# A change to a kernel

A Trainium2 kernel in raw Bass for eight cores. Each change is traced through the code before it is run; then its result is given, and at the end why.

## The inputs

From the reference program:

~~~python
D_MODEL = 4096
BATCH = 4
SEQ = 2048
DEPTH = 1
ATTN_WIDTH = D_MODEL // 2
CONV_WIDTH = D_MODEL - ATTN_WIDTH
MIX_WIDTH = ATTN_WIDTH + CONV_WIDTH
HEAD_DIM = 128
V_HEAD_DIM = 2 * HEAD_DIM
N_DIFF_HEADS = ATTN_WIDTH // V_HEAD_DIM
CONV_GROUP = 128
N_CONV_GROUPS = CONV_WIDTH // CONV_GROUP
CONV_TAPS = 31
ROPE_THETA = 500000.0
ROPE_DIM = HEAD_DIM // 4
D_FF = -(-8 * D_MODEL // (3 * 256)) * 256
Q_BLOCK = 128
Q_COLS = N_DIFF_HEADS * 2 * HEAD_DIM
K_COLS = N_DIFF_HEADS * 2 * HEAD_DIM
V_COLS = N_DIFF_HEADS * V_HEAD_DIM
GLU_COLS = 2 * CONV_WIDTH
N_IN = Q_COLS + K_COLS + V_COLS + GLU_COLS
DEEPNORM_ALPHA = (2 * DEPTH) ** 0.25
DEEPNORM_BETA = (8 * DEPTH) ** -0.25
LN_EPS = 1e-5
MAX_POS_OFFSET = 1024
kernel_name = 'hybrid_diffattn_conformer_deepnorm'
def setup_inputs(seed: int = 0) -> dict:
    key = jax.random.key(seed)
    ks = jax.random.split(key, 24)
    f32 = jnp.float32
    L, D, F = DEPTH, D_MODEL, D_FF
    def nrm(k, shape, scale):
        return jax.random.normal(k, shape, f32) * scale
    x = nrm(ks[0], (BATCH, SEQ, D), 1.0)
    offset = jax.random.randint(ks[1], (BATCH, 1), 0, MAX_POS_OFFSET, dtype=jnp.int32)
    positions = offset + jnp.arange(SEQ, dtype=jnp.int32)[None, :]
    w_in = nrm(ks[2], (L, D, N_IN), D ** -0.5)
    b_glu = nrm(ks[3], (L, GLU_COLS), 0.02)
    conv_w = nrm(ks[4], (L, CONV_TAPS, CONV_WIDTH), CONV_TAPS ** -0.5)
    conv_b = nrm(ks[5], (L, CONV_WIDTH), 0.02)
    conv_ln_g = 1.0 + nrm(ks[6], (L, CONV_WIDTH), 0.02)
    conv_ln_b = nrm(ks[7], (L, CONV_WIDTH), 0.02)
    lam_q1 = nrm(ks[8], (L, HEAD_DIM), 0.1)
    lam_k1 = nrm(ks[9], (L, HEAD_DIM), 0.1)
    lam_q2 = nrm(ks[10], (L, HEAD_DIM), 0.1)
    lam_k2 = nrm(ks[11], (L, HEAD_DIM), 0.1)
    subln_g = 1.0 + nrm(ks[12], (L, V_HEAD_DIM), 0.02)
    w_o = nrm(ks[13], (L, MIX_WIDTH, D), MIX_WIDTH ** -0.5 * DEEPNORM_BETA)
    ln1_g = 1.0 + nrm(ks[14], (L, D), 0.02)
    ln1_b = nrm(ks[15], (L, D), 0.02)
    w_gate = nrm(ks[16], (L, D, F), D ** -0.5)
    w_up = nrm(ks[17], (L, D, F), D ** -0.5)
    w_down = nrm(ks[18], (L, F, D), F ** -0.5 * DEEPNORM_BETA)
    ln2_g = 1.0 + nrm(ks[19], (L, D), 0.02)
    ln2_b = nrm(ks[20], (L, D), 0.02)
    return {'x': x, 'positions': positions, 'w_in': w_in, 'b_glu': b_glu,
            'conv_w': conv_w, 'conv_b': conv_b, 'conv_ln_g': conv_ln_g, 'conv_ln_b': conv_ln_b,
            'lam_q1': lam_q1, 'lam_k1': lam_k1, 'lam_q2': lam_q2, 'lam_k2': lam_k2,
            'subln_g': subln_g, 'w_o': w_o, 'ln1_g': ln1_g, 'ln1_b': ln1_b,
            'w_gate': w_gate, 'w_up': w_up, 'w_down': w_down, 'ln2_g': ln2_g, 'ln2_b': ln2_b}
~~~

## The kernel

This version passes the check below. Parts that the changes do not touch are left out, as marked.

~~~python
import itertools
import math
import numpy as np
import concourse.bass as bass
import concourse.mybir as mybir
from concourse.bass_utils import run_bass_kernel_spmd
F32 = mybir.dt.float32
BF16 = mybir.dt.bfloat16
I32 = mybir.dt.int32
AF = mybir.ActivationFunctionType
ALU = mybir.AluOpType
AX = mybir.AxisListType
D = 4096
S = 2048
B = 4
TA = 1088
TB = S - TA
# ... lines 18 to 24 stand in the diff
SM_SCALE = 128.0 ** -0.5
NEG = -1.0e30
W_Q = 0
W_K = 16
W_V = 32
W_A = 48
W_G = 64
W_O = 80
# ... lines 33 to 39 stand in the diff
C_CLNG = C_CONVB + 16
C_CLNB = C_CLNG + 16
C_LN1G = C_CLNB + 16
C_LN1B = C_LN1G + 32
C_LN2G = C_LN1B + 32
C_LN2B = C_LN2G + 32
C_INVF = C_LN2B + 32
# ... lines 47 to 52 left out
class Buf:
    __slots__ = ("name", "writer", "readers", "sem", "cnt", "tw", "tr", "we")
    def __init__(self, name):
        self.name = name
        self.writer = None
        self.readers = []
# ... lines 59 to 63 left out
class SemPool:
# ... lines 65 to 70 left out
    def get(self):
        if self.i == len(self.sems):
            self.sems.append(self.nc.alloc_semaphore(name=f"s{self.i}"))
        s = self.sems[self.i]
        self.i += 1
        return s
COMPUTE = ("pe", "act", "dve", "pool")
class Prog:
    def __init__(self, nc, pool):
# ... lines 80 to 83 left out
        self.esem = {e: pool.get() for e in COMPUTE}
        self.ecnt = {e: 0 for e in COMPUTE}
        self.waited = {e: {} for e in self.eng}
# ... lines 87 to 89 left out
        self.dq = {}
        self.nid = 0
    def buf(self, name, dma=False):
        b = Buf(f"{name}#{self.nid}")
        self.nid += 1
        if dma:
            b.sem = self.sempool.get()
            self.dmabufs.append(b)
        return b
    def _waits(self, eng, toks):
# ... lines 100 to 104 left out
        for t in toks:
            if t is None:
                continue
            key, sem, val, src = t
# ... lines 109 to 132 left out
    def ready(self, reads, writes, eng="pe"):
# ... lines 134 to 139 left out
    def _time(self, eng, reads, writes, cost):
        t0 = max(self.clock[eng], self.ready(reads, writes, eng))
        t1 = t0 + cost
# ... lines 143 to 149 left out
    def op(self, eng, fn, reads=(), writes=(), cost=0.2):
        toks = self._deps(reads, writes)
        waits = self._waits(eng, toks)
        self.ecnt[eng] += 1
        tok = ("e_" + eng, self.esem[eng], self.ecnt[eng], eng)
        self.q[eng].append((waits, [fn], (self.esem[eng], 1)))
        self._time(eng, reads, writes, cost)
        self._update(tok, reads, writes)
# ... lines 158 to 166 left out
    def dma(self, queue, fns, reads, writes, owner, nbytes=0, extra=()):
        toks = self._deps(reads, writes) + list(extra)
        waits = self._waits(queue, toks)
        owner.cnt += 16 * len(fns)
        tok = ("d_" + owner.name, owner.sem, owner.cnt, "dma")
        self.q[queue].append((waits, list(fns), (owner.sem, 16)))
        t0 = max(self.clock[queue], self.ready(reads, writes, queue))
        self.clock[queue] = t0 + 0.1 * len(fns)
        if queue == "pool":
# ... lines 176 to 183 stand in the diff
        for b in writes:
            b.tw = t1
            b.tr = 0.0
            b.we = "dma"
        self._update(tok, reads, writes)
    def barrier(self):
        toks = self.snapshot()
        for e in self.eng:
            self.pending[e] = list(toks)
    def fence(self, targets, toks=None):
        toks = self.snapshot() if toks is None else toks
        for e in targets:
            self.pending[e] = self.pending[e] + list(toks)
    def replay(self, name, e):
        for waits, fns, inc in self.q[name]:
            for sem, val in waits:
                e.wait_ge(sem, val)
            for fn in fns:
                ins = fn(e)
                ins.then_inc(inc[0], inc[1])
        for sem, val in self._waits(name, []):
            e.wait_ge(sem, val)
def mmc(n):
    return max(64.0, n / 2.4 + 2.5) * 1e-3
def dvc(n):
    return (150.0 + 1.042 * n) * 1e-3
def acc_(n):
    return (190.0 + 0.834 * n) * 1e-3
class Mem:
# ... lines 213 to 217 left out
    def at(self, name, shape, dt, off):
        n = int(np.prod(shape[1:])) * (2 if dt == BF16 else 4)
        assert off + n <= self.top, (self.tag, name, off, n, self.top)
        return self.nc.alloc_sbuf_tensor_at(self.tag + name, list(shape), dt, offset=off), (off + n + 31) // 32 * 32
    def new(self, name, shape, dt):
        t, self.cur = self.at(name, shape, dt, self.cur)
        return t
def build_variant(nc, P, env, kind):
    tag = "ab"[kind]
    T = TB if kind else TA
    XN = XB0 if kind else TA
    XO = TA - XB0 if kind else 0
    Q0 = TA if kind else 0
    KEYS = S if kind else TA
    G = T // 2
# ... lines 233 to 239 stand in the diff
    IDENT = M.new("ident", [128, 128], BF16)
    MASK = M.new("mask", [128, 128], BF16)
    ONESF = M.new("onesf", [128, 128], F32)
    ONESC = M.new("onesc", [128, 128], BF16)
    G8 = M.new("g8", [128, 256], F32)
    LAMC = M.new("lamc", [128, 2], F32)
    AG1 = M.new("ag1", [128, 32], F32)
    AB1 = M.new("ab1", [128, 32], F32)
    EPSC = M.new("epsc", [128, 1], F32)
    SETb = P.buf("setup")
    KR = [CSTb, SETb]
    SLOT0 = M.cur
    SL = [M.at(f"sl{i}", [128, 4096], BF16, SLOT0 + 8192 * i)[0] for i in range(8)]
    SLh = [[P.buf(f"sl{i}{h}", dma=True) for h in range(2)] for i in range(8)]
# ... lines 254 to 259 stand in the diff
    BKb = [P.buf(f"bk{i}") for i in range(8)]
    class Ring:
        def __init__(self, ids):
            self.ids = list(ids)
            self.i = 0
        def peek(self):
            return self.ids[self.i % len(self.ids)]
        def next(self):
            r = self.ids[self.i % len(self.ids)]
            self.i += 1
            return r
    ringsl = Ring(range(4))
    ringgl = Ring(range(4, 8))
    def slot_half(s, half, widx, src_half=None):
        sh = half if src_half is None else src_half
        P.dma("pool", [lambda e: e.dma_start(out=SL[s][:, half * 2048:(half + 1) * 2048],
                                             in_=wst[widx * 128:(widx + 1) * 128, sh * 2048:(sh + 1) * 2048])],
              reads=[], writes=[SLh[s][half]], owner=SLh[s][half], nbytes=128 * 8192)
    def load_slot(widx, ring=ringsl):
        s = ring.next()
        for half in range(2):
            slot_half(s, half, widx)
        return s
# ... lines 283 to 324 left out
    up = [SLh[i][h] for i in range(4) for h in range(2)]
    def sop(eng, fn, reads=(), writes=(), cost=1.2):
        P.op(eng, fn, reads=[CSTb, TMPb, SCRb] + list(reads), writes=[SCRb, SETb] + up + list(writes), cost=cost)
# ... lines 328 to 376 left out
    class Job:
# ... lines 378 to 383 left out
        def part(self, k0, k1):
# ... lines 385 to 390 left out
            def fn(e):
                for kc in range(k0, k1):
                    ins = e.matmul(bk[0:self.rows, 0:self.n], lhsT=self.lhs(kc), rhs=self.rhs(kc), start=(kc == 0), stop=(kc == 31))
                return ins
            rd = [XTg[g] for g in range(k0 // 4, (k1 + 3) // 4)]
# ... lines 396 to 411 left out
    def splits(n, c0=0):
# ... lines 413 to 439 left out
        co, si = CO[:, x0:x0 + n], SI[:, x0:x0 + n]
# ... lines 441 to 453 left out
    def qk(wbase, o, dram, dlist, chunks, CO, SI, cb, scale, ring, first=None, part=None):
# ... lines 455 to 480 left out
    def vpanel(h, tiles, ring, kmaj=False):
        slots = [load_slot(W_V + 2 * h + k) for k in range(2)]
# ... lines 483 to 529 left out
    def glu(g, slots=None, done=()):
        if slots is None:
            slots = (load_slot(W_A + g, ringgl), load_slot(W_G + g, ringgl))
        for ci, (c0, n) in enumerate(gchunks):
# ... lines 534 to 552 left out
        for _ in range(4):
# ... lines 554 to 557 left out
        for ci, (c0, n) in enumerate(gchunks):
# ... lines 559 to 563 left out
        if sum(2 for _ in js) >= 8:
            break
    for _ in kmajor([j for q in js for j in q[2:]]):
        pass
    for g, ci, jg, ja in js:
        c0, n = gchunks[ci]
        glu_evac(g, c0, n, ja.bank, jg.bank)
    for g in range(2):
        for _ in glu(g, gs[g], pre_done[g]):
# ... lines 573 to 594 left out
        for _ in ogen:
# ... lines 596 to 602 left out
        for _ in glu(g):
            pump()
    ringp1.ids = [0, 1, 5, 6, 7] if kind else [0, 1]
# ... lines 606 to 616 left out
    SQ = [None] * 2
# ... lines 618 to 631 left out
    gview = lambda ap: ap.rearrange("p (c w) -> p c w", c=NCH)
    glslots = [SLh[i][h] for i in range(4, 8) for h in range(2)]
    def conv_ln():
        SB = [[2, 3], [6, 7]] if NCH == 2 else [[2], [4]]
        QB = [4, 5] if NCH == 2 else [3]
# ... lines 637 to 644 left out
            def fn(e):
                for c in range(NCH):
                    e.matmul(BK[sb[c]][:, 0:CW], lhsT=ONESC[:, :], rhs=CV[:, g, c * CW:(c + 1) * CW], start=(g == 0), stop=(g == 15))
                for c in range(NCH):
                    ins = e.matmul(BK[QB[c]][:, 0:CW], lhsT=ONESC[:, :], rhs=SQ[x][:, c * CW:(c + 1) * CW], start=(g == 0), stop=(g == 15))
                return ins
# ... lines 651 to 704 left out
    QTH = [p2.new(f"qth{i}", [128, 2, T], BF16) for i in range(2)]
    KTH = [p2.new(f"kth{i}", [128, 2, KEYS], BF16) for i in range(2)]
    VH = [p2.new(f"vh{i}", [128, NKT, 256], BF16) for i in range(2)]
    MST = [p2.new(f"mst{i}", [128, 2, T], BF16) for i in range(2)]
    ON = [p2.new(f"on{i}", [128, 256], BF16) for i in range(2)]
# ... lines 710 to 712 left out
    PT = [p2.new(f"pt{i}", [128, 4, 128], BF16) for i in range(2)]
# ... lines 714 to 716 left out
    PR_ = [p3.new(f"pr{i}", [128, 512], BF16) for i in range(NP_)]
# ... lines 718 to 729 left out
    BT, BO = 6, 7
# ... lines 731 to 757 left out
    class Step:
# ... lines 759 to 780 left out
                    def fn(e, m=m):
                        ins = e.matmul(BK[bk + m][0:nq, 0:w], lhsT=QTH[x][:, m, self.q0:self.q0 + nq], rhs=KTH[x][:, m, c0:c0 + w],
                                       start=True, stop=not diag)
                        if diag:
                            dw = self.kend - self.dk0
                            off = self.qs - self.dk0
                            ins = e.matmul(BK[bk + m][0:nq, self.dk0 - c0:self.kend - c0], lhsT=IDENT[:, off:off + nq], rhs=MASK[:, 0:dw],
                                           start=False, stop=True)
                        return ins
# ... lines 790 to 846 left out
        def tr(self, ci):
# ... lines 848 to 852 left out
            def emit():
                def fn(e):
                    for j in range(nj):
                        kw = min(128, w - 128 * j)
                        ins = e.matmul(BK[BT][0:kw, j * 128:j * 128 + nq], lhsT=PR_[pr][0:nq, j * 128:j * 128 + kw], rhs=IDENT[0:nq, 0:nq],
                                       start=True, stop=True)
                    return ins
                P.op("pe", fn, reads=rd, writes=wr, cost=nj * 0.081)
            return rd, wr, emit
        def trout(self, ci):
            nq = self.nq
            c0, w = self.chunks[ci]
# ... lines 865 to 869 left out
            src = BK[BT][0:kw, 0:nj * 128].rearrange("p (j q) -> p j q", j=nj)[:, :, 0:nq]
            P.op("act", lambda e: e.activation(out=PT[pt][0:kw, 0:nj, 0:nq], in_=src, func=AF.Copy),
                 reads=[BKb[BT]], writes=[PTb[pt]], cost=acc_(nj * nq))
        def pv(self, ci):
            x, nq = self.x, self.nq
            c0, w = self.chunks[ci]
# ... lines 876 to 879 left out
            rd, wr = [PTb[pt], VHb[x]], [BKb[BO]]
            def emit():
                def fn(e):
                    for j in range(nj):
                        kw = min(128, w - 128 * j)
                        ins = e.matmul(BK[BO][0:nq, 0:256], lhsT=PT[pt][0:kw, j, 0:nq], rhs=VH[x][0:kw, c0 // 128 + j, :],
                                       start=(ci == 0 and j == 0), stop=(lastc and j == nj - 1))
                    return ins
# ... lines 888 to 908 left out
        def ot(self):
            nq, y = self.nq, self.y
            rd, wr = [ONb[y]] + KR, [BKb[BT]]
            def emit():
                def fn(e):
                    for c in range(2):
                        ins = e.matmul(BK[BT][:, c * 128:c * 128 + nq], lhsT=ON[y][0:nq, c * 128:(c + 1) * 128], rhs=IDENT[0:nq, 0:nq],
                                       start=True, stop=True)
                    return ins
                P.op("pe", fn, reads=rd, writes=wr, cost=0.162)
            return rd, wr, emit
        def otout(self):
            nq, y, z = self.nq, self.y, self.h % 2
            src = BK[BT][:, 0:256].rearrange("p (c q) -> p c q", c=2)[:, :, 0:nq]
# ... lines 923 to 930 left out
    def attention():
# ... lines 932 to 941 left out
        while slot < len(work) or comb or trq or pvq or norm or otq or facs:
# ... lines 943 to 994 left out
                if n == 1 and len(comb) <= 4:
                    break
            if fa:
                for f in fa[1][2]:
                    f()
                comb += [(fa[0], c) for c in range(len(fa[0].chunks))]
# ... lines 1001 to 1010 stand in the diff
    xres_src = xto.rearrange("(c p) t -> p c t", p=128)
    def mix_load(half, gi, over=()):
# ... lines 1013 to 1020 stand in the diff
        s = None
        for dc in range(32):
            if dc % 2 == 0:
                s = ringsl.next()
            hh = dc % 2
            slot_half(s, hh, W_O + dc, half)
            if first:
                x = dc % 2
                P.dma("sp", [lambda e, x=x, dc=dc: e.dma_start(out=XR[x][:, :], in_=xres_src[:, dc, XO + tsl.start:XO + tsl.stop])], reads=[], writes=[XRb[x]], owner=XRb[x],
                      nbytes=512 * G)
            banks = [units.next() for _ in range(NCH)] if first else None
            u = None if first else units.next()
# ... lines 1033 to 1044 stand in the diff
                    cs = slice(c * CW, (c + 1) * CW)
                    P.op("dve", lambda e, x=x, cs=cs, out=out, dc=dc: e.scalar_tensor_tensor(out=ACC[:, dc, cs], in0=XR[x][:, cs], scalar=ALPHA, in1=out,
                                                                                      op0=ALU.mult, op1=ALU.add),
                         reads=[XRb[x]] + ob, writes=[ACCb[dc]], cost=dvc(CW))
# ... lines 1049 to 1055 stand in the diff
            self.bufs = [BKb[b] for b in banks]
            self.ap = PS[:, 512 * banks[0]:512 * (banks[-1] + 1)].rearrange("p (c w) -> p c w", c=NCH)[:, :, 0:CW]
        def mm(self, c):
            return BK[self.banks[c]][:, 0:CW]
    class Units:
        def __init__(self, groups):
            self.u = [Unit(g) for g in groups]
            self.i = 0
            self.pin = set()
        def next(self):
            while True:
                k = self.i % len(self.u)
                self.i += 1
                if k not in self.pin:
                    return self.u[k]
    def wo_pre():
        mix_load(1, 0, RTb + STGb + VSTb + [COSPb if kind else COSb])
        yield from wo_half(0, 1, ringp1, XRESP, XRESPb, True)
# ... lines 1074 to 1089 left out
    def weave(gen):
        for ms in gen:
# ... lines 1092 to 1110 left out
            rd, wr, emit = ms
# ... lines 1112 to 1122 left out
    if kind:
        while fill_step():
            pass
        ringp1.ids = list(range(8))
        for _ in vpanel(7, own_v, ringp1, kmaj=True):
            pass
        first = [load_slot(W_K + i) for i in range(4)]
        for _ in load_x(xtp, 1024):
            pass
        for _ in qk(W_K, 0, kts, KD[0], prev_k, COSP, SINP, COSPb, 1.0, ringp1, first):
            pass
        done.add(("pk", 0))
        ringp1.ids = [0, 1]
        fl[0] = itertools.chain(prev_items(), wo_pre())
        nxt[0] = None
    att_fence[0] = P.snapshot()
    P.fence(("act", "dve"), att_fence[0])
# ... lines 1140 to 1311 stand in the diff
    dr = lambda n, s, dt, kind: nc.dram_tensor(n, s, dt, kind=kind).ap()
    env = dict(
        wst=dr("wst", [NSLOT * 128, 4096], F32, "ExternalInput"),
        xto=dr("xto", [D, TA], F32, "ExternalInput"),
        xtp=dr("xtp", [D, XB0], F32, "ExternalInput"),
        posb=dr("posb", [128, S], I32, "ExternalInput"),
        cst=dr("cst", [128, NCST], F32, "ExternalInput"),
        tmp=dr("tmp", [128, NTMP], F32, "ExternalInput"),
        kind=dr("kind", [1, 16], I32, "ExternalInput"),
        yt=dr("yt", [D, TA], F32, "ExternalOutput"),
        qts=dr("qts", [2, 1024, TA], BF16, "Internal"),
# ... lines 1323 to 1328 stand in the diff
    pool = SemPool(nc)
    progs = []
    for kind in range(2):
        pool.rewind()
        P = Prog(nc, pool)
        build_variant(nc, P, env, kind)
        progs.append(P)
    flag = env["kind"]
# ... lines 1337 to 1343 left out
    with nc.Block() as block:
        @block.tensor
        def _(e):
            run(e, "pe")
        @block.scalar
        def _(e):
            run(e, "act")
        @block.vector
        def _(e):
            run(e, "dve")
        @block.gpsimd
        def _(e):
            run(e, "pool")
        @block.sync
        def _(e):
            run(e, "sp")
    return nc
def build_wstream(w_in, w_o, w_gate, w_up, w_down):
    wst = np.empty((NSLOT, 128, 4096), dtype=np.float32)
    def put_x(base, W, col0):
        Pn = W[:, col0:col0 + 256].reshape(32, 128, 256)
        for kq in range(2):
            wst[base + kq] = Pn[kq * 16:(kq + 1) * 16].transpose(1, 0, 2).reshape(128, 4096)
    def put_s(idx, W, cols):
        wst[idx] = W[:, cols].reshape(32, 128, 128).transpose(1, 0, 2).reshape(128, 4096)
# ... lines 1369 to 1376 left out
    for h in range(8):
        put_x(W_V + 2 * h, w_in, 4096 + 256 * h)
    for g in range(16):
        put_s(W_A + g, w_in, slice(6144 + 128 * g, 6144 + 128 * (g + 1)))
        put_s(W_G + g, w_in, slice(8192 + 128 * g, 8192 + 128 * (g + 1)))
    for dc in range(32):
        put_s(W_O + dc, w_o, slice(128 * dc, 128 * (dc + 1)))
# ... lines 1384 to 1390 stand in the diff
def prep_inputs(inp):
    g = lambda n: np.asarray(inp[n][0])
    x = np.asarray(inp["x"], dtype=np.float32)
    pos = np.asarray(inp["positions"]).astype(np.int32)
    wst = build_wstream(g("w_in"), g("w_o"), g("w_gate"), g("w_up"), g("w_down"))
    cst = np.zeros((128, NCST), dtype=np.float32)
    cst[:, C_BGLU:C_BGLU + 32] = col32(g("b_glu"))
    cst[:, C_CONVW:C_CONVW + 496] = g("conv_w").reshape(31, 16, 128).transpose(2, 1, 0).reshape(128, 496)
    for c, n, w in ((C_CONVB, "conv_b", 16), (C_CLNG, "conv_ln_g", 16), (C_CLNB, "conv_ln_b", 16), (C_LN1G, "ln1_g", 32), (C_LN1B, "ln1_b", 32),
                    (C_LN2G, "ln2_g", 32), (C_LN2B, "ln2_b", 32)):
# ... lines 1401 to 1406 left out
    for k, nm in enumerate(("lam_q1", "lam_k1", "lam_q2", "lam_k2")):
# ... lines 1408 to 1433 left out
~~~

## The check

Each version is built for the chip and then run in the instruction-level simulator with its race detector on. The run must end, and the outputs must be finite and agree with the reference within bounds. A version can fail by a data race, a semaphore race, a deadlock, NaN or inf, wrong values, a read of memory that it has not written, or a refusal by the build. The simulator fills memory that was never written with NaN and refuses most reads of bytes that still belong to an earlier tile. The race detector takes semaphore waits and drains, with what follows from them, as order. Queue order serves between TensorE's matmuls and transposes, except in the row-tile case below; on another engine it does not order a compute instruction's write after an earlier compute instruction's read, whatever the distance. It also counts as data races, when nothing orders them, two engines on one PSUM bank and 32-partition quadrant, reads included; two matmuls from different row tiles of one tiling mode into one bank and quadrant; and two Pool instructions in which different Q7 cores both read or both write the same 16 partitions, the cores being counted from each operand's start partition. A wait on an engine's compute instruction covers its earlier compute instructions. Most reads of SBUF or PSUM bytes last written under another tensor's name are refused, padding included.

## Change 1, to the kernel above

~~~diff
--- before.py
+++ after.py
@@ -18,7 +18,10 @@
 XB0 = 1024
 DFF = 11008
 NFB = DFF // 128
-FBG = 4
+KS = 4
+KL = 14
+NS = (NFB - KL) // KS
+NP1 = 5
 ALPHA = 2.0 ** 0.25
 LAMBDA_INIT = 0.8 - 0.6 * math.exp(0.0)
 EPS = 1e-5
@@ -33,7 +36,8 @@
 W_GT = 112
 W_UP = 112 + NFB
 W_DW = 112 + 2 * NFB
-NSLOT = 112 + 3 * NFB
+W_DL = W_DW + 4 * NS
+NSLOT = W_DL + 16
 C_BGLU = 0
 C_CONVW = C_BGLU + 32
 C_CONVB = C_CONVW + 16 * 31
@@ -176,8 +180,8 @@
             d = max(self.dq.get(queue, 0.0), t0) + nbytes / 315e3
             t1 = d + 2.0
         else:
-            d = max(self.dq.get(queue, 0.0), t0) + nbytes / 150e3
-            t1 = d + 5.0
+            d = max(self.dq.get(queue, 0.0), t0) + nbytes / 200e3
+            t1 = d + 3.0
         self.dq[queue] = d
         for b in reads:
             b.tr = max(b.tr, t1)
@@ -233,7 +237,7 @@
     NCH = 1 if G <= 512 else 2
     CW = G // NCH
     wst, xto, xtp, posb, cst, tmp, yt = (env[k] for k in ("wst", "xto", "xtp", "posb", "cst", "tmp", "yt"))
-    kts, qts, vsd, cvd, mts, PS = (env[k] for k in ("kts", "qts", "vsd", "cvd", "mts", "PS"))
+    kts, qts, vsd, cvd, mts, hsd, rsd, PS = (env[k] for k in ("kts", "qts", "vsd", "cvd", "mts", "hsd", "rsd", "PS"))
     M = Mem(nc, tag, (nc.sbuf_base + 63) // 64 * 64, nc.sbuf_top)
     CST = M.new("cst", [128, NCST], F32)
     CSTb = P.buf("cst", dma=True)
@@ -254,6 +258,7 @@
     XOFF = SLOT0 + 8 * 8192
     XSZ = max(32 * XN * 2, 32 * G * 4)
     ROFF = XOFF + XSZ
+    assert XOFF + 32 * T * 4 <= nc.sbuf_top and 32 * T * 4 <= XSZ + 64 * G * 2 + 8192
     XT, xe = M.at("xt", [128, 32, XN], BF16, XOFF)
     XTg = [P.buf(f"xt{k}", dma=True) for k in range(8)]
     BK = [PS[:, 512 * i:512 * (i + 1)] for i in range(8)]
@@ -1001,10 +1006,10 @@
             if cur and ci == len(st.chunks) - 1:
                 facs = (st, st.factors())
             slot += 1
-    MH, f0 = M.at("mh", [128, 32, G], BF16, ROFF)
+    HB = [M.at(f"hb{i}", [128, 32, G], BF16, ROFF + 64 * G * i)[0] for i in range(2)]
     ACC, _ = M.at("acc", [128, 32, G], F32, XOFF)
-    MHb = [P.buf(f"mh{k}") for k in range(32)]
-    MHd = P.buf("mhd", dma=True)
+    HBb = [[P.buf(f"hb{i}{k}") for k in range(32)] for i in range(2)]
+    MHd = [P.buf("mhd", dma=True) for _ in range(2)]
     ACCb = [P.buf(f"acc{i}") for i in range(32)]
     XRESPb = [P.buf("xresp", dma=True) for _ in range(2)]
     mpos = lambda kc: (kc - 16) % 32
@@ -1013,8 +1018,8 @@
         tsl = slice(gi * G, (gi + 1) * G)
         k0 = 16 * half
         rd = MTC[gi] if half else MTA
-        P.dma("sp", [lambda e, q=q: e.dma_start(out=MH[:, mpos(k0 + 4 * q):mpos(k0 + 4 * q) + 4, :], in_=mts[k0 + 4 * q:k0 + 4 * q + 4, :, tsl].rearrange("c p t -> p c t"))
-                     for q in range(4)], reads=rd, writes=[MHb[mpos(k)] for k in range(k0, k0 + 16)] + list(over), owner=MHd, nbytes=16 * 256 * G)
+        P.dma("sp", [lambda e, q=q: e.dma_start(out=HB[gi][:, mpos(k0 + 4 * q):mpos(k0 + 4 * q) + 4, :], in_=mts[k0 + 4 * q:k0 + 4 * q + 4, :, tsl].rearrange("c p t -> p c t"))
+                     for q in range(4)], reads=rd, writes=[HBb[gi][mpos(k)] for k in range(k0, k0 + 16)] + list(over), owner=MHd[gi], nbytes=16 * 256 * G)
     def wo_half(gi, half, units, XR, XRb, first):
         tsl = slice(gi * G, (gi + 1) * G)
         k0 = 16 * half
@@ -1033,12 +1038,12 @@
             for c in range(NCH):
                 out, ob = (BK[banks[c]][:, 0:CW], [BKb[banks[c]]]) if first else (u.mm(c), u.bufs)
                 for k1 in range(0, 16, 4):
-                    rd = [SLh[s][hh]] + [MHb[mpos(k0 + k)] for k in range(k1, k1 + 4)]
+                    rd = [SLh[s][hh]] + [HBb[gi][mpos(k0 + k)] for k in range(k1, k1 + 4)]
                     yield rd, ob
                     def fn(e, out=out, s=s, hh=hh, k1=k1, c=c):
                         for k in range(k1, k1 + 4):
                             ins = e.matmul(out, lhsT=SL[s][:, hh * 2048 + k * 128:hh * 2048 + (k + 1) * 128],
-                                           rhs=MH[:, mpos(k0 + k), c * CW:(c + 1) * CW], start=(k == 0), stop=(k == 15))
+                                           rhs=HB[gi][:, mpos(k0 + k), c * CW:(c + 1) * CW], start=(k == 0), stop=(k == 15))
                         return ins
                     P.op("pe", fn, reads=rd, writes=ob, cost=4 * mmc(CW))
                 if first:
@@ -1049,7 +1054,7 @@
             if not first:
                 a = gview(ACC[:, dc, :])
                 P.op("dve", lambda e, a=a, u=u: e.tensor_tensor(out=a, in0=a, in1=u.ap, op=ALU.add), reads=[ACCb[dc]] + u.bufs, writes=[ACCb[dc]], cost=dvc(G))
-                ln_accum(dc)
+                ln_accum(dc, ACC[:, dc, :], ACCb[dc])
     class Unit:
         def __init__(self, banks):
             self.banks = banks
@@ -1140,172 +1145,249 @@
     weave(attention())
     while fill_step():
         pass
-    ringsl.ids = list(range(8))
+    ringsl.ids = list(range(5))
     snap3 = P.snapshot()
-    XRES = [None] * 2
-    SQC = [None] * 2
-    OST = [None] * 2
-    HID = [None] * 2
+    S0 = SLOT0 + 5 * 8192
+    GB = (G * 4 + 31) // 32 * 32
+    f0 = S0
+    XRES, AST, SQC = [None] * 2, [None] * 2, [None] * 2
     for i in range(2):
-        HID[i], f0 = M.at(f"hid{i}", [128, FBG, G], BF16, f0)
         XRES[i], f0 = M.at(f"xres{i}", [128, G], F32, f0)
-        SQC[i], f0 = M.at(f"sqc{i}", [128, G], F32, f0)
-        OST[i], f0 = M.at(f"ost{i}", [128, G], F32, f0)
+        AST[i], f0 = M.at(f"ast{i}", [128, G], F32, f0)
     SUMV, f0 = M.at("sumv", [128, G], F32, f0)
     SQV, f0 = M.at("sqv", [128, G], F32, f0)
     LTMP, f0 = M.at("ltmp", [128, G], F32, f0)
-    HIDb = [P.buf("hid") for _ in range(2)]
+    HRB = KS * T * 2
+    HR0 = SLOT0 + 4 * 8192
+    RS0 = HR0 + 2 * HRB
+    E0 = RS0 + 2 * T * 4
+    assert f0 <= E0
+    HID = [None] * 2
+    for i in range(2):
+        SQC[i], E0 = M.at(f"sqc{i}", [128, G], F32, E0)
+        HID[i], E0 = M.at(f"hid{i}", [128, G], BF16, E0)
+    assert E0 <= SLOT0 + 8 * 8192
     XRESb = [P.buf("xres", dma=True) for _ in range(2)]
+    ASTb = [P.buf("ast", dma=True) for _ in range(2)]
     SQCb = [P.buf("sqc") for _ in range(2)]
-    OSTb = [P.buf("ost", dma=True) for _ in range(2)]
+    HIDb = [P.buf("hid", dma=True) for _ in range(2)]
     SUMVb, SQVb, LSTb = P.buf("sumv"), P.buf("sqv"), P.buf("lst")
     P.fence(("act", "dve", "sp", "pool"), snap3)
     UN = Units([[i] for i in range(8)] if NCH == 1 else [[2 * i, 2 * i + 1] for i in range(4)])
     GV = lambda t: gview(t[:, :])
-    def ln_accum(dc):
+    ln = dict(SUMV=SUMV, SQV=SQV, LTMP=LTMP, SQC=SQC, SUMVb=SUMVb, SQVb=SQVb, LSTb=LSTb, SQCb=SQCb)
+    def ln_accum(dc, A, Ab):
         x = dc % 2
+        SU, SV, SC = ln["SUMV"], ln["SQV"], ln["SQC"]
+        SUb, SVb, SCb = ln["SUMVb"], ln["SQVb"], ln["SQCb"]
         if dc == 0:
-            P.op("dve", lambda e: e.tensor_copy(out=SUMV[:, :], in_=ACC[:, 0, :]), reads=[ACCb[0]], writes=[SUMVb], cost=dvc(G / 2))
-            P.op("act", lambda e: e.activation(out=SQV[:, :], in_=ACC[:, 0, :], func=AF.Square), reads=[ACCb[0]], writes=[SQVb], cost=acc_(G))
+            P.op("dve", lambda e: e.tensor_copy(out=SU[:, :], in_=A), reads=[Ab], writes=[SUb], cost=dvc(G / 2))
+            P.op("act", lambda e: e.activation(out=SV[:, :], in_=A, func=AF.Square), reads=[Ab], writes=[SVb], cost=acc_(G))
         else:
-            P.op("dve", lambda e: e.tensor_tensor(out=SUMV[:, :], in0=SUMV[:, :], in1=ACC[:, dc, :], op=ALU.add), reads=[ACCb[dc], SUMVb], writes=[SUMVb], cost=dvc(G))
-            P.op("act", lambda e: e.activation(out=SQC[x][:, :], in_=ACC[:, dc, :], func=AF.Square), reads=[ACCb[dc]], writes=[SQCb[x]], cost=acc_(G))
-            P.op("dve", lambda e: e.tensor_tensor(out=SQV[:, :], in0=SQV[:, :], in1=SQC[x][:, :], op=ALU.add), reads=[SQCb[x], SQVb], writes=[SQVb], cost=dvc(G))
-    def ln_finish(us, uq):
-        P.op("act", lambda e: e.activation(out=GV(LTMP), in_=us.ap, func=AF.Square), reads=us.bufs, writes=[LSTb], cost=acc_(G))
-        P.op("dve", lambda e: e.tensor_tensor(out=GV(LTMP), in0=uq.ap, in1=GV(LTMP), op=ALU.subtract), reads=uq.bufs + [LSTb], writes=[LSTb], cost=dvc(G))
-        P.op("act", lambda e: e.activation(out=LTMP[:, :], in_=LTMP[:, :], func=AF.Sqrt, bias=EPSC[:, 0:1], scale=1.0), reads=[LSTb] + KR, writes=[LSTb], cost=acc_(G) + 1.4)
-        P.op("dve", lambda e: e.reciprocal(out=uq.ap, in_=GV(LTMP)), reads=[LSTb], writes=uq.bufs, cost=6.5e-3 * G)
-    def ln_mm(u, src, rd, start, stop):
+            P.op("dve", lambda e: e.tensor_tensor(out=SU[:, :], in0=SU[:, :], in1=A, op=ALU.add), reads=[Ab, SUb], writes=[SUb], cost=dvc(G))
+            P.op("act", lambda e: e.activation(out=SC[x][:, :], in_=A, func=AF.Square), reads=[Ab], writes=[SCb[x]], cost=acc_(G))
+            P.op("dve", lambda e: e.tensor_tensor(out=SV[:, :], in0=SV[:, :], in1=SC[x][:, :], op=ALU.add), reads=[SCb[x], SVb], writes=[SVb], cost=dvc(G))
+    def ln_mm(u, src, rd):
         def fn(e):
             for c in range(NCH):
-                ins = e.matmul(u.mm(c), lhsT=ONESF[:, :], rhs=src(c), start=start, stop=stop)
+                ins = e.matmul(u.mm(c), lhsT=ONESF[:, :], rhs=src[:, c * CW:(c + 1) * CW], start=True, stop=True)
             return ins
         P.op("pe", fn, reads=rd + KR, writes=u.bufs, cost=4 * mmc(G))
-    def ln_stats_acc():
+    def ln_stats():
         us, uq = UN.next(), UN.next()
-        ln_mm(us, lambda c: SUMV[:, c * CW:(c + 1) * CW], [SUMVb], True, True)
-        ln_mm(uq, lambda c: SQV[:, c * CW:(c + 1) * CW], [SQVb], True, True)
-        ln_finish(us, uq)
+        LT, LTb = ln["LTMP"], ln["LSTb"]
+        ln_mm(us, ln["SUMV"], [ln["SUMVb"]])
+        ln_mm(uq, ln["SQV"], [ln["SQVb"]])
+        P.op("act", lambda e: e.activation(out=GV(LT), in_=us.ap, func=AF.Square), reads=us.bufs, writes=[LTb], cost=acc_(G))
+        P.op("dve", lambda e: e.tensor_tensor(out=GV(LT), in0=uq.ap, in1=GV(LT), op=ALU.subtract), reads=uq.bufs + [LTb], writes=[LTb], cost=dvc(G))
+        P.op("act", lambda e: e.activation(out=LT[:, :], in_=LT[:, :], func=AF.Sqrt, bias=EPSC[:, 0:1], scale=1.0), reads=[LTb] + KR, writes=[LTb], cost=acc_(G) + 1.4)
+        P.op("dve", lambda e: e.reciprocal(out=uq.ap, in_=GV(LT)), reads=[LTb], writes=uq.bufs, cost=6.5e-3 * G)
+        UN.pin = {UN.u.index(us), UN.u.index(uq)}
         return us, uq
-    def ln_stats_mm():
-        us, uq = UN.next(), UN.next()
-        for dc in range(32):
-            x = dc % 2
-            P.op("act", lambda e, dc=dc, x=x: e.activation(out=SQC[x][:, :], in_=ACC[:, dc, :], func=AF.Square), reads=[ACCb[dc]], writes=[SQCb[x]], cost=acc_(G))
-            ln_mm(us, lambda c, dc=dc: ACC[:, dc, c * CW:(c + 1) * CW], [ACCb[dc]], dc == 0, dc == 31)
-            ln_mm(uq, lambda c, x=x: SQC[x][:, c * CW:(c + 1) * CW], [SQCb[x]], dc == 0, dc == 31)
-        ln_finish(us, uq)
-        return us, uq
-    def ln_norm(dc, us, uq):
-        a = gview(ACC[:, dc, :])
-        P.op("dve", lambda e: e.tensor_tensor(out=a, in0=a, in1=us.ap, op=ALU.subtract), reads=[ACCb[dc]] + us.bufs, writes=[ACCb[dc]], cost=dvc(G))
-        P.op("dve", lambda e: e.tensor_tensor(out=a, in0=a, in1=uq.ap, op=ALU.mult), reads=[ACCb[dc]] + uq.bufs, writes=[ACCb[dc]], cost=dvc(G))
-    def c1_chunk(dc, gi):
-        s = load_slot(W_O + dc)
+    def ln_norm(A, Ab, us, uq):
+        a = gview(A)
+        P.op("dve", lambda e: e.tensor_tensor(out=a, in0=a, in1=us.ap, op=ALU.subtract), reads=[Ab] + us.bufs, writes=[Ab], cost=dvc(G))
+        P.op("dve", lambda e: e.tensor_tensor(out=a, in0=a, in1=uq.ap, op=ALU.mult), reads=[Ab] + uq.bufs, writes=[Ab], cost=dvc(G))
+    RSD = [[P.buf("rsd") for _ in range(32)] for _ in range(2)]
+    def ln1_chunk(dc, us, uq, gi):
+        x = dc % 2
+        A = ACC[:, dc, :]
+        ln_norm(A, ACCb[dc], us, uq)
+        P.op("act", lambda e: e.activation(out=HB[gi][:, dc, :], in_=A, func=AF.Identity, scale=CST[:, C_LN1G + dc:C_LN1G + dc + 1],
+                                           bias=CST[:, C_LN1B + dc:C_LN1B + dc + 1]), reads=[ACCb[dc]] + KR, writes=[HBb[gi][dc]], cost=acc_(G) + 0.2)
+        P.op("act", lambda e: e.activation(out=AST[x][:, :], in_=A, func=AF.Identity, scale=AG1[:, dc:dc + 1], bias=AB1[:, dc:dc + 1]),
+             reads=[ACCb[dc]] + KR, writes=[ASTb[x]], cost=acc_(G) + 0.2)
+        P.dma("act", [lambda e: e.dma_start(out=rsd[dc, :, gi * G:(gi + 1) * G], in_=AST[x][:, :])], reads=[ASTb[x]], writes=[RSD[gi][dc]], owner=ASTb[x], nbytes=512 * G)
+    def xres_load(dc, gi):
         x = dc % 2
         t0 = XO + gi * G
         P.dma("sp", [lambda e: e.dma_start(out=XRES[x][:, :], in_=xres_src[:, dc, t0:t0 + G])], reads=[], writes=[XRESb[x]], owner=XRESb[x], nbytes=512 * G)
+    def wo_chunk(dc, gi):
+        s = load_slot(W_O + dc)
+        x = dc % 2
+        if dc == 0:
+            xres_load(0, gi)
+        if dc < 31:
+            xres_load(dc + 1, gi)
         u = UN.next()
         def fn(e):
             for kc in range(32):
                 for c in range(NCH):
-                    ins = e.matmul(u.mm(c), lhsT=SL[s][:, kc * 128:(kc + 1) * 128], rhs=MH[:, mpos(kc), c * CW:(c + 1) * CW], start=(kc == 0), stop=(kc == 31))
+                    ins = e.matmul(u.mm(c), lhsT=SL[s][:, kc * 128:(kc + 1) * 128], rhs=HB[gi][:, mpos(kc), c * CW:(c + 1) * CW], start=(kc == 0), stop=(kc == 31))
             return ins
-        P.op("pe", fn, reads=MHb + SLh[s], writes=u.bufs, cost=32 * NCH * mmc(CW))
+        P.op("pe", fn, reads=HBb[gi] + SLh[s], writes=u.bufs, cost=32 * NCH * mmc(CW))
         P.op("dve", lambda e: e.scalar_tensor_tensor(out=gview(ACC[:, dc, :]), in0=GV(XRES[x]), scalar=ALPHA, in1=u.ap, op0=ALU.mult, op1=ALU.add),
              reads=[XRESb[x]] + u.bufs, writes=[ACCb[dc]], cost=dvc(G))
-        ln_accum(dc)
+        ln_accum(dc, ACC[:, dc, :], ACCb[dc])
+    HSD = [[P.buf("hsd") for _ in range(NFB)] for _ in range(2)]
+    hidi = [0]
+    def GU(fb, groups):
+        sg_, su = load_slot(W_GT + fb), load_slot(W_UP + fb)
+        for gi in groups:
+            ug, uu = UN.next(), UN.next()
+            x = hidi[0] % 2
+            hidi[0] += 1
+            for s, u in ((sg_, ug), (su, uu)):
+                for c in range(NCH):
+                    def fn(e, s=s, u=u, c=c):
+                        for kc in range(32):
+                            ins = e.matmul(u.mm(c), lhsT=SL[s][:, kc * 128:(kc + 1) * 128], rhs=HB[gi][:, kc, c * CW:(c + 1) * CW], start=(kc == 0), stop=(kc == 31))
+                        return ins
+                    P.op("pe", fn, reads=HBb[gi] + SLh[s], writes=u.bufs, cost=32 * mmc(CW))
+            P.op("act", lambda e, x=x, ug=ug: e.activation(out=GV(SQC[x]), in_=ug.ap, func=AF.Silu), reads=ug.bufs, writes=[SQCb[x]], cost=acc_(G))
+            P.op("dve", lambda e, x=x, uu=uu: e.tensor_tensor(out=GV(HID[x]), in0=GV(SQC[x]), in1=uu.ap, op=ALU.mult),
+                 reads=[SQCb[x]] + uu.bufs, writes=[HIDb[x]], cost=dvc(G))
+            P.dma("sp", [lambda e, x=x: e.dma_start(out=hsd[fb, :, gi * G:(gi + 1) * G], in_=HID[x][:, :])], reads=[HIDb[x]], writes=[HSD[gi][fb]], owner=HIDb[x],
+                  nbytes=256 * G)
+    mix_load(0, 0)
+    mix_load(1, 1)
+    mix_load(0, 1)
+    for _ in wo_half(0, 0, UN, XRES, XRESb, False):
+        pass
+    us, uq = ln_stats()
+    for dc in range(32):
+        ln1_chunk(dc, us, uq, 0)
+        wo_chunk(dc, 1)
+    UN.pin = set()
+    ringsl.ids = list(range(4))
+    GU(0, [0])
+    us, uq = ln_stats()
+    for k in range(NP1 - 1):
+        for dc in range(8 * k, 8 * k + 8):
+            ln1_chunk(dc, us, uq, 1)
+        GU(k + 1, [0])
+    UN.pin = set()
+    for fb in range(NP1):
+        GU(fb, [1])
+    NB = 2 * NCH
+    YA, _ = M.at("ya", [128, 32, T], F32, XOFF)
+    YAb = [P.buf(f"ya{i}") for i in range(32)]
+    HR = [M.at(f"hr{i}", [128, KS, T], BF16, HR0 + HRB * i)[0] for i in range(2)]
+    HRb = [P.buf(f"hr{i}", dma=True) for i in range(2)]
+    YD = [P.buf(f"yd{q}", dma=True) for q in range(4)]
+    bview = lambda ap: ap.rearrange("p (c w) -> p c w", c=NB)
+    lnold = SLh[4] + XRESb + ASTb + [SUMVb, SQVb, LSTb]
+    wide = [list(range(i, i + NB)) for i in range(0, 8, NB)]
+    wi = [0]
+    def hid_load(sp):
+        P.dma("sp", [lambda e, fi=fi: e.dma_start(out=HR[sp % 2][:, fi, :], in_=hsd[KS * sp + fi, :, :][:, 0:T]) for fi in range(KS)],
+              reads=[HSD[gi][KS * sp + fi] for gi in range(2) for fi in range(KS)], writes=[HRb[sp % 2]] + (lnold if sp < 2 else []), owner=HRb[sp % 2],
+              nbytes=KS * 256 * T)
+    def res_load(q):
+        d0 = 8 * q
+        old = ACCb if q < 2 else HBb[0] + HBb[1]
+        P.dma("sp", [lambda e: e.dma_start(out=YA[:, d0:d0 + 8, :], in_=rsd[d0:d0 + 8, :, 0:T].rearrange("c p t -> p c t"))],
+              reads=[RSD[gi][dc] for gi in range(2) for dc in range(d0, d0 + 8)], writes=YAb[d0:d0 + 8] + old, owner=YD[q], nbytes=8 * 512 * T)
+    for fb in range(NP1, NFB):
+        GU(fb, [0, 1])
+        if fb == NP1 + 2:
+            res_load(0)
+            res_load(1)
+            hid_load(0)
+            hid_load(1)
+    res_load(2)
+    res_load(3)
+    order = [(sp, q) for h in range(2) for sp in range(2) for q in range(2 * h, 2 * h + 2)] + [(sp, q) for sp in range(2, NS) for q in range(4)]
+    for sp, q in order:
+        for _ in range(1):
+            s = load_slot(W_DW + 4 * sp + q)
+            for dcl in range(8):
+                dc = 8 * q + dcl
+                banks = wide[wi[0] % len(wide)]
+                wi[0] += 1
+                def fn(e, banks=banks, s=s, dcl=dcl, sp=sp):
+                    for c in range(NB):
+                        for fi in range(KS):
+                            ins = e.matmul(BK[banks[c]][:, 0:CW], lhsT=SL[s][:, (dcl * KS + fi) * 128:(dcl * KS + fi + 1) * 128],
+                                           rhs=HR[sp % 2][:, fi, c * CW:(c + 1) * CW], start=(fi == 0), stop=(fi == KS - 1))
+                    return ins
+                P.op("pe", fn, reads=[HRb[sp % 2], SLh[s][dcl // 4]], writes=[BKb[b] for b in banks], cost=KS * NB * mmc(CW))
+                src = PS[:, 512 * banks[0]:512 * (banks[-1] + 1)].rearrange("p (c w) -> p c w", c=NB)[:, :, 0:CW]
+                y = bview(YA[:, dc, :])
+                P.op("dve", lambda e, src=src, y=y: e.tensor_tensor(out=y, in0=y, in1=src, op=ALU.add),
+                     reads=[YAb[dc]] + [BKb[b] for b in banks], writes=[YAb[dc]], cost=dvc(T))
+        if q == 3 and sp + 2 < NS:
+            hid_load(sp + 2)
+    HF0 = [RS0, HR0]
+    HF = [M.at(f"hf{i}", [128, KL, G], BF16, HF0[i])[0] for i in range(2)]
+    assert HF0[0] + KL * G * 2 <= SLOT0 + 8 * 8192 and KL * G * 2 <= 2 * HRB
+    HFb = [P.buf(f"hf{i}", dma=True) for i in range(2)]
+    WP = [M.at(f"wp{i}", [128, KL * 128], BF16, SLOT0 + 4096 * i)[0] for i in range(4)]
+    WPb = [P.buf(f"wp{i}", dma=True) for i in range(4)]
+    e0 = SLOT0 + 2 * 8192
+    T2 = {}
+    for n in ("s", "v", "l", "c0", "c1", "o0", "o1"):
+        T2[n], e0 = M.at("t2" + n, [128, G], F32, e0)
+    assert e0 <= SLOT0 + 4 * 8192
+    OST = [T2["o0"], T2["o1"]] + [M.at(f"os{i}", [128, G], F32, HF0[0] + i * GB)[0] for i in range(6)]
+    assert 6 * GB <= KL * G * 2
+    OSTb = [P.buf("ost", dma=True) for _ in range(8)]
+    s23 = [SLh[i][h] for i in (2, 3) for h in range(2)]
+    ln.update(SUMV=T2["s"], SQV=T2["v"], LTMP=T2["l"], SQC=[T2["c0"], T2["c1"]], SUMVb=P.buf("s2"), SQVb=P.buf("v2"), LSTb=P.buf("l2"),
+              SQCb=[P.buf("c2") for _ in range(2)])
+    for gi in range(2):
+        k0 = KS * NS
+        P.dma("sp", [lambda e, gi=gi: e.dma_start(out=HF[gi][:, 0:KL // 2, :], in_=hsd[k0:k0 + KL // 2, :, gi * G:(gi + 1) * G].rearrange("f p t -> p f t")),
+                     lambda e, gi=gi: e.dma_start(out=HF[gi][:, KL // 2:KL, :], in_=hsd[k0 + KL // 2:k0 + KL, :, gi * G:(gi + 1) * G].rearrange("f p t -> p f t"))],
+              reads=[HSD[gi][fb] for fb in range(k0, NFB)], writes=[HFb[gi]] + (HRb if gi else SQCb + HIDb), owner=HFb[gi], nbytes=KL * 256 * G)
+    P.fence(("dve", "act"), [b.writer for b in s23] + [t for b in s23 for t in b.readers])
     ytv = yt.rearrange("(c p) t -> p c t", p=128)
+    def piece(n):
+        dc, x = n % 32, n % 4
+        P.dma("pool", [lambda e: e.dma_start(out=WP[x][:, :], in_=wst[(W_DL + dc // 2) * 128:(W_DL + dc // 2 + 1) * 128, (dc % 2) * KL * 128:(dc % 2 + 1) * KL * 128])],
+              reads=[], writes=[WPb[x]] + (SLh[0] + SLh[1] if n < 4 else []), owner=WPb[x], nbytes=128 * KL * 512)
     def ln2_chunk(dc, us, uq, gi):
-        x = dc % 2
-        ln_norm(dc, us, uq)
-        P.op("act", lambda e: e.activation(out=OST[x][:, :], in_=ACC[:, dc, :], func=AF.Identity,
-                                           scale=CST[:, C_LN2G + dc:C_LN2G + dc + 1], bias=CST[:, C_LN2B + dc:C_LN2B + dc + 1]),
-             reads=[ACCb[dc]] + KR, writes=[OSTb[x]], cost=acc_(G) + 0.2)
-        P.dma("act", [lambda e: e.dma_start(out=ytv[:, dc, gi * G:(gi + 1) * G], in_=OST[x][:, :])], reads=[OSTb[x]], writes=[], owner=OSTb[x], nbytes=512 * G)
-    def mm32(u, s, c):
-        def fn(e):
-            for kc in range(32):
-                ins = e.matmul(u.mm(c), lhsT=SL[s][:, kc * 128:(kc + 1) * 128], rhs=MH[:, kc, c * CW:(c + 1) * CW], start=(kc == 0), stop=(kc == 31))
+        x = 2 + dc % 6 if gi else dc % 2
+        A = YA[:, dc, gi * G:(gi + 1) * G]
+        ln_norm(A, YAb[dc], us, uq)
+        P.op("act", lambda e: e.activation(out=OST[x][:, :], in_=A, func=AF.Identity, scale=CST[:, C_LN2G + dc:C_LN2G + dc + 1],
+                                           bias=CST[:, C_LN2B + dc:C_LN2B + dc + 1]), reads=[YAb[dc]] + KR, writes=[OSTb[x]] + ([HFb[0]] if gi and dc < 6 else []), cost=acc_(G) + 0.2)
+        P.dma("sp", [lambda e: e.dma_start(out=ytv[:, dc, gi * G:(gi + 1) * G], in_=OST[x][:, :])], reads=[OSTb[x]], writes=[], owner=OSTb[x], nbytes=512 * G)
+    for n in range(4):
+        piece(n)
+    st2 = None
+    for n in range(64):
+        gi, dc, x = n // 32, n % 32, n % 4
+        u = UN.next()
+        def fn(e, u=u, gi=gi, x=x):
+            for c in range(NCH):
+                for fi in range(KL):
+                    ins = e.matmul(u.mm(c), lhsT=WP[x][:, fi * 128:(fi + 1) * 128], rhs=HF[gi][:, fi, c * CW:(c + 1) * CW], start=(fi == 0), stop=(fi == KL - 1))
             return ins
-        P.op("pe", fn, reads=MHb + SLh[s], writes=u.bufs, cost=32 * mmc(CW))
-    for gi in range(2):
-        if gi == 0:
-            mix_load(0, 0)
-            for _ in wo_half(0, 0, UN, XRES, XRESb, False):
-                pass
-        us, uq = ln_stats_acc()
-        for dc in range(32):
-            ln_norm(dc, us, uq)
-            P.op("act", lambda e, dc=dc: e.activation(out=MH[:, dc, :], in_=ACC[:, dc, :], func=AF.Identity,
-                                                      scale=CST[:, C_LN1G + dc:C_LN1G + dc + 1], bias=CST[:, C_LN1B + dc:C_LN1B + dc + 1]),
-                 reads=[ACCb[dc]] + KR, writes=[MHb[dc]], cost=acc_(G) + 0.2)
-            P.op("act", lambda e, dc=dc: e.activation(out=ACC[:, dc, :], in_=ACC[:, dc, :], func=AF.Identity,
-                                                      scale=AG1[:, dc:dc + 1], bias=AB1[:, dc:dc + 1]),
-                 reads=[ACCb[dc]] + KR, writes=[ACCb[dc]], cost=acc_(G) + 0.2)
-        sbs = [list(range(i, min(i + FBG, NFB))) for i in range(0, NFB, FBG)]
-        def hid_out(fb, fi, hx, ug, uu):
-            x = fb % 2
-            P.op("act", lambda e: e.activation(out=GV(SQC[x]), in_=ug.ap, func=AF.Silu), reads=ug.bufs, writes=[SQCb[x]], cost=acc_(G))
-            P.op("dve", lambda e: e.tensor_tensor(out=gview(HID[hx][:, fi, :]), in0=GV(SQC[x]), in1=uu.ap, op=ALU.mult),
-                 reads=[SQCb[x]] + uu.bufs, writes=[HIDb[hx]], cost=dvc(G))
-        def GU(si):
-            hx = si % 2
-            fbs = sbs[si]
-            fi0 = 0
-            if si == 0:
-                ss = [load_slot(w + fb) for fb in fbs[:2] for w in (W_GT, W_UP)]
-                uu = [UN.next() for _ in ss]
-                for kc in range(32):
-                    for s, u in zip(ss, uu):
-                        def fn(e, s=s, u=u, kc=kc):
-                            for c in range(NCH):
-                                ins = e.matmul(u.mm(c), lhsT=SL[s][:, kc * 128:(kc + 1) * 128], rhs=MH[:, kc, c * CW:(c + 1) * CW], start=(kc == 0), stop=(kc == 31))
-                            return ins
-                        P.op("pe", fn, reads=[MHb[kc], SLh[s][kc // 16]], writes=u.bufs, cost=NCH * mmc(CW))
-                for fi, fb in enumerate(fbs[:2]):
-                    hid_out(fb, fi, hx, uu[2 * fi], uu[2 * fi + 1])
-                fi0 = 2
-            for fi, fb in list(enumerate(fbs))[fi0:]:
-                sg_, su = load_slot(W_GT + fb), load_slot(W_UP + fb)
-                ug, uu = UN.next(), UN.next()
-                for s, u in ((sg_, ug), (su, uu)):
-                    for c in range(NCH):
-                        mm32(u, s, c)
-                hid_out(fb, fi, hx, ug, uu)
-        def DOWN(si):
-            hx = si % 2
-            fbs = sbs[si]
-            slots = [load_slot(W_DW + fb) for fb in fbs]
-            for dc in range(32):
-                u = UN.next()
-                def fn(e, u=u, dc=dc):
-                    for c in range(NCH):
-                        for fi in range(len(fbs)):
-                            ins = e.matmul(u.mm(c), lhsT=SL[slots[fi]][:, dc * 128:(dc + 1) * 128], rhs=HID[hx][:, fi, c * CW:(c + 1) * CW],
-                                           start=(fi == 0), stop=(fi == len(fbs) - 1))
-                    return ins
-                P.op("pe", fn, reads=[HIDb[hx]] + [b for s in slots for b in SLh[s]], writes=u.bufs, cost=len(fbs) * NCH * mmc(CW))
-                a = gview(ACC[:, dc, :])
-                P.op("dve", lambda e, a=a, u=u: e.tensor_tensor(out=a, in0=a, in1=u.ap, op=ALU.add), reads=[ACCb[dc]] + u.bufs, writes=[ACCb[dc]], cost=dvc(G))
-        for si in range(len(sbs) + 1):
-            if si < len(sbs):
-                GU(si)
-            if si >= 1:
-                DOWN(si - 1)
-        us, uq = ln_stats_mm()
-        if gi == 0:
-            mix_load(1, 1)
-            mix_load(0, 1)
-            UN.pin = {UN.u.index(us), UN.u.index(uq)}
-            for dc in range(32):
-                ln2_chunk(dc, us, uq, 0)
-                c1_chunk(dc, 1)
-            UN.pin = set()
-        else:
-            for dc in range(32):
-                ln2_chunk(dc, us, uq, 1)
+        P.op("pe", fn, reads=[HFb[gi], WPb[x]], writes=u.bufs, cost=KL * NCH * mmc(CW))
+        if n + 4 < 64:
+            piece(n + 4)
+        if n == 32:
+            st2 = ln_stats()
+        A = YA[:, dc, gi * G:(gi + 1) * G]
+        P.op("dve", lambda e, u=u, A=A: e.tensor_tensor(out=gview(A), in0=gview(A), in1=u.ap, op=ALU.add), reads=[YAb[dc]] + u.bufs, writes=[YAb[dc]], cost=dvc(G))
+        ln_accum(dc, A, YAb[dc])
+        if gi and n >= 33:
+            ln2_chunk(n - 33, st2[0], st2[1], 0)
+    ln2_chunk(31, st2[0], st2[1], 0)
+    us, uq = ln_stats()
+    for dc in range(32):
+        ln2_chunk(dc, us, uq, 1)
     P.barrier()
 def build_program():
     nc = bass.Bass("TRN2", target_bir_lowering=False)
@@ -1323,6 +1405,8 @@
         kts=dr("kts", [2, 1024, S], BF16, "Internal"),
         vsd=dr("vsd", [8, S, 256], BF16, "Internal"),
         cvd=dr("cvd", [16, 128, TA], BF16, "Internal"),
+        hsd=dr("hsd", [NFB, 128, TA], BF16, "Internal"),
+        rsd=dr("rsd", [32, 128, TA], F32, "Internal"),
         mts=dr("mts", [32, 128, TA], BF16, "Internal"),
         PS=nc.alloc_psum_tensor("ps", [128, 4096], F32),
     )
@@ -1384,7 +1468,12 @@
     for fb in range(NFB):
         put_s(W_GT + fb, w_gate, slice(128 * fb, 128 * (fb + 1)))
         put_s(W_UP + fb, w_up, slice(128 * fb, 128 * (fb + 1)))
-        wst[W_DW + fb] = w_down[fb * 128:(fb + 1) * 128, :]
+    for sp in range(NS):
+        part = w_down[sp * KS * 128:(sp + 1) * KS * 128, :].reshape(KS, 128, 4, 8, 128)
+        wst[W_DW + 4 * sp:W_DW + 4 * sp + 4] = part.transpose(2, 1, 3, 0, 4).reshape(4, 128, 4096)
+    part = w_down[NS * KS * 128:, :].reshape(KL, 128, 16, 2, 128)
+    wst[W_DL:W_DL + 16] = 0.0
+    wst[W_DL:W_DL + 16, :, 0:2 * KL * 128] = part.transpose(2, 1, 3, 0, 4).reshape(16, 128, 2 * KL * 128)
     return wst.reshape(NSLOT * 128, 4096)
 def col32(v):
     return np.ascontiguousarray(v.reshape(-1, 128).T)
~~~

### Trace

Step 1. Hunks in order.
- Constants: KS=4, KL=14, NS=(86-14)/4=18, NP1=5.
- W_DL=284+72=356, NSLOT=372.
- Cost model numbers only, in `P.dma`.
- env gains DRAM tensors `hsd` and `rsd`.
- A new assert bounds the 32*T*4 bytes at XOFF.
- MH becomes HB[0], HB[1] at ROFF and ROFF+64G, with HBb and MHd per group.
- `mix_load` and `wo_half` index HB by gi; `ln_accum` takes A, Ab.
- The tail is rewritten: ringsl has 5, then 4 slots; XRES, AST, SUMV, SQV, LTMP, SQC and HID lie in slots 5 to 7; GU spills hidden blocks to `hsd`; the residual spills to `rsd`; YA, HR, wide banks, HF, WP and eight OST tiles follow.
- The host packing of w_down changes.

Step 2. Does the new space fit? Variant a: T=1088, G=544, NCH=2, CW=272. XSZ=69632 and HB is 2*34816, so YA's 139264 bytes equal XSZ+128G. Slots plus YA take 65536+139264=204800. Constants after CST take 256+256+512+256+1024+32+128+128+32=2624. CST has more than 704 columns, about 2.9 KB. The sum above sbuf_base is near 210300, against about 208 KiB. NCST and sbuf_base are not printed, so the sum stays open by those, but it appears to fit. Variant b is smaller.

Step 3. The slot area, variant a, relative to SLOT0. f0 runs 40960+7*2176=56192. RS0=32768+17408=50176 and E0=50176+8704=58880, so `assert f0 <= E0` holds. SQC and HID add 6528, giving 65408 <= 65536. Variant b: 54400 <= 55808, end 61568. HF takes 15232 bytes: 50176+15232=65408, and 15232 <= 17408. All asserts hold.

Step 4. Is the w_down packing right? `transpose(2, 1, 3, 0, 4)` on (fi,p,q,dcl,col) gives column (dcl*4+fi)*128, as the matmul reads; half dcl//4 agrees. For the tail the column is (dc%2)*1792+fi*128, which `piece` slices. Correct.

Step 5. wo and LN1. `mix_load(1,1)` and `mix_load(0,1)` are in flight together on MHd[1], 64 each. `wo_chunk` reads all of HBb[1], so its highest required value is 128, the full total; no wait for 64 alone is needed. ln1_chunk(dc,0) reads ACC[dc] before wo_chunk(dc,1) overwrites it, through ACCb[dc]. XRES prefetch of dc+1 overwrites the tile read by dc-1, already recorded. Variant a has 4 units with 2 pinned, so `UN.next()` still finds two. The functions `ln1_chunk(dc, us, uq, gi)` and `wo_chunk(dc, gi)` hold gi as a parameter, so their stored lambdas see a fixed value.

Step 6. When do stored lambdas run? `self.q[eng].append((waits, [fn], ...))` stores them, and `replay` calls `ins = fn(e)` only inside `nc.Block()`, long after both variants are traced. Any loop variable a lambda uses without a default therefore has its final value. Each new closure has to be read for this.

Step 7. GU. It has `for gi in groups:` inside its body, so gi is one cell per GU call. The matmul is `def fn(e, s=s, u=u, c=c):` and reads `rhs=HB[gi][:, kc, ...]`; gi is not bound. The store is `lambda e, x=x: e.dma_start(out=hsd[fb, :, gi * G:(gi + 1) * G], in_=HID[x][:, :])`; x is bound, gi is not; fb is a parameter and is safe.
First calls: GU(0..4,[0]) end with gi=0, and GU(0..4,[1]) end with gi=1. Both are right, since each list has one member.
GU(5,[0,1]): at replay gi=1 for both trips. Both trips multiply HB[1], and both stores write hsd[5, :, G:2G]. The same holds for fb=6 up to 85.

Step 8. Are these two stores ordered? The recorded writes are `writes=[HSD[gi][fb]]`, evaluated at trace time: HSD[0][5], then HSD[1][5], two Bufs, so no wait arises between them. hidi is 10 at fb=5, so the trips use x=0 and x=1. The second store waits for the DVE write of HID[1]. That DVE write waits for SQCb[1], its banks, and the last store out of HID[1], from GU(4,[1]). None of these waits on the HID[0] store. The first store's completion is waited on only by the HID[0] write of fb=6. Both are issued from sp, and the Trainium skill on DMA says two DMAs through one queue are not ordered; only the completion semaphore orders them. So two DMA writes hit the same DRAM bytes with nothing between them, on every schedule.

Step 9. What follows further on? hid_load(1), after fb=7, reads hsd[4..7, :, 0:T]. Columns 0:G of fb 5, 6 and 7 are never written, so it reads the NaN fill. That is met later than fb=5. The matmuls reading HB[1] under HBb[0] are themselves ordered at fb=5, because PE already waited for HBb[1] in GU(0,[1]).

Step 10. The remaining places. res_load(0) and (1) cover exactly ACC in variant a; in b they end at 61440, also ACC; (2) and (3) list all of HBb. hid_load(0) lists lnold, which covers slot 4 and the LN tiles. HR is reloaded only after q==3 of the same parity. The wide banks 4*272 and 2*480 give T. HF[0] lists SQCb and HIDb, and sp waited on SUMV, SQV and LTMP in hid_load(0). The tail loop's `def fn(e, u=u, gi=gi, x=x)` binds gi, and the HF loads bind gi too. k0 there has one value in the printed scope. No further fault shows.

Step 11. Ranking. Two of the faults that come from the unbound gi are the unordered double store to hsd[5, :, G:2G], and the later read of never-written hsd columns, giving NaN. The store pair is certain and comes first in the program. The forecast is a data race in DRAM; if the detector missed it, NaN would follow.

Verdict before the run: it fails with a data race (chance of passing: 3 in 100).

### Result

The version failed with a data race.

~~~text
RaceCondition: Single-core race (core 0)
WRITE(hsd) without proper synchronization with prior op WRITE(hsd) that updates s75 to 96, but this WRITE only waited on s75 >= 80. Both are SDMA packets (numbered per (queue, engine) ring, over the whole run, in the order their producers registered them): prior is packets on HWDGE queue of SP (qSPDynamicHW) engines 0,1,2,3,4,5,6,7,8,9,10,11,12,13,14,15 (#317 on engine 0); current is packets on HWDGE queue of SP (qSPDynamicHW) engines 0,1,2,3,4,5,6,7,8,9,10,11,12,13,14,15 (#318 on engine 0): same ring (engine 0), but no packet from #317 up to (not including) #318 carries DMB or WB, and a bit o [cut]
Prior Instruction I-113240 :  SP DMACopy out=[dt.bfloat16@hsd_set+696864:[[1088, 128], [1, 544]]] in=[dt.bfloat16@ahid0_146_set:[[544, 128], [1, 544]]] queue=qSPDynamicHW mode=Copy oob_is_err=True cce_op=AluOpType.bypass single_packet=False ant_dge_precooked=True  update:S[s75]+=16
Current Instruction I-113242 :  SP DMACopy out=[dt.bfloat16@hsd_set+696864:[[1088, 128], [1, 544]]] in=[dt.bfloat16@ahid1_148_set:[[544, 128], [1, 544]]] queue=qSPDynamicHW mode=Copy oob_is_err=True cce_op=AluOpType.bypass single_packet=False ant_dge_precooked=True  update:S[s76]+=16
~~~

## Trying a fix

Step 7 found it: `gi` unbound in `GU`. Offset 696864 is 5*128*1088+544, so both stores hit hsd[5, :, G:2G]. s75 at 96 is the sixth store from HID[0]; 80 was the fifth, as step 8 says. The message is cut. Each stored closure must bind `gi`.

~~~diff
--- before.py
+++ after.py
@@ -1250,5 +1250,5 @@
             for s, u in ((sg_, ug), (su, uu)):
                 for c in range(NCH):
-                    def fn(e, s=s, u=u, c=c):
+                    def fn(e, s=s, u=u, c=c, gi=gi):
                         for kc in range(32):
                             ins = e.matmul(u.mm(c), lhsT=SL[s][:, kc * 128:(kc + 1) * 128], rhs=HB[gi][:, kc, c * CW:(c + 1) * CW], start=(kc == 0), stop=(kc == 31))
@@ -1258,5 +1258,5 @@
             P.op("dve", lambda e, x=x, uu=uu: e.tensor_tensor(out=GV(HID[x]), in0=GV(SQC[x]), in1=uu.ap, op=ALU.mult),
                  reads=[SQCb[x]] + uu.bufs, writes=[HIDb[x]], cost=dvc(G))
-            P.dma("sp", [lambda e, x=x: e.dma_start(out=hsd[fb, :, gi * G:(gi + 1) * G], in_=HID[x][:, :])], reads=[HIDb[x]], writes=[HSD[gi][fb]], owner=HIDb[x],
+            P.dma("sp", [lambda e, x=x, gi=gi: e.dma_start(out=hsd[fb, :, gi * G:(gi + 1) * G], in_=HID[x][:, :])], reads=[HIDb[x]], writes=[HSD[gi][fb]], owner=HIDb[x],
                   nbytes=256 * G)
     mix_load(0, 0)
~~~

With `gi` bound, the matmuls read the group that `HBb[gi]` orders, and the two stores of one block write disjoint columns, each matching its `HSD[gi][fb]`. All columns that `hid_load` and the HF loads read are then written. No space or count changes. The remaining risk is a second fault in the down projection or the final normalisation, which the race kept from running; a recount of their tiles, banks and waits shows none. Chance of passing: 80 in 100.

The patched version passed the check.

The pass confirms that the unbound `gi` was the only fault the check meets; a chip was not tried. The patch cures it, adds no wait and gives nothing up. The two bindings were not run apart. "as step 8 says" is false: step 8 names the last store out of `HID[1]`, not the fifth out of `HID[0]`. "Each stored closure must bind `gi`" is too wide: in `ln1_chunk` and `wo_chunk` it is a parameter.

## Why change 1 failed

A completion semaphore, not a shared ring, orders two DMA writes. The rule comes from the message and from the Trainium skill on DMA. Before the change, hidden blocks stayed in `HID` in SBUF, and the single `MH` was not indexed by `gi`, so these closures had no `gi` to bind. A chip would be harmed: the kernel would read `hsd` columns that it never wrote.

The trace in hindsight. The forecast was right, by the true cause. Steps 6 to 8 decided it, and the message confirms the block, the two sources and the unordered pair.

One side remark in step 8 is false: the first store's completion "is waited on only by the HID[0] write of fb=6". `hid_load(1)`, traced after `fb` 7, also lists `HSD[0][5]` among its reads. Both come after the second store, so nothing changes.

Step 9's unwritten columns follow from the code but no run reached them; the patched version lacks that hole, since its stores bind `gi`. Step 2's space total rested on the unprinted `NCST` and `sbuf_base`; that the build reached simulation settles it.

To carry over. Where closures are queued and called after tracing, check that every outer variable they use that is rebound before the call is bound when the closure is defined, especially when a loop moves inside a helper: dependency lists evaluated at trace time can name other bytes than the replayed instruction touches.
